# A change to a kernel

A Trainium2 kernel in Tile. Each change is traced through the code before it is run; then its result is given, and at the end why.

## The inputs

From the reference program:

~~~python
D_MODEL = 1024
BATCH = 1
SEQ = 1024
DEPTH = 1
DEC_BATCH = 1
DEC_SEQ = 32
PAST_LEN = 1024
CHUNK = 64
D_ATT = D_MODEL // 2
D_SSM = D_MODEL // 2
D_MIX = D_ATT + D_SSM
N_HEADS = D_ATT // 64
HEAD_DIM = 64
SSM_GROUP = 16
N_SSM_GROUPS = D_SSM // SSM_GROUP
STATE_DIM = 64
Q_BLOCK = 128
EPS = 1e-6
D_IN = 4 * D_ATT + 2 * D_SSM
kernel_name = 'hymba_s5_stickbreaking_stream_step'
~~~

The reference program's inputs, by name, type and shape:

~~~text
x_prompt: float32 [1, 1024, 1024]
x_sample: float32 [1, 32, 1024]
cache_k: float32 [1, 1, 1024, 8, 64]
cache_v: float32 [1, 1, 1024, 8, 64]
state_ssm_re: float32 [1, 1, 32, 64]
state_ssm_im: float32 [1, 1, 32, 64]
ln_g: float32 [1, 1024]
w_in: float32 [1, 1024, 3072]
ssm_a_re: float32 [1, 32, 64]
ssm_a_im: float32 [1, 32, 64]
ssm_log_dt: float32 [1, 32]
ssm_b_re: float32 [1, 32, 64, 16]
ssm_b_im: float32 [1, 32, 64, 16]
ssm_c_re: float32 [1, 32, 16, 64]
ssm_c_im: float32 [1, 32, 16, 64]
ssm_d: float32 [1, 512]
w_glu: float32 [1, 512, 512]
b_glu: float32 [1, 512]
g_att: float32 [1, 512]
g_ssm: float32 [1, 512]
w_out: float32 [1, 1024, 1024]
final_g: float32 [1024]
~~~

## The kernel

This version passes the check below. Parts that the changes do not touch are left out, as marked.

~~~python
import math
from contextlib import ExitStack
import concourse.bass as bass
import concourse.tile as tile
from concourse import mybir
from concourse._compat import with_exitstack
F32 = mybir.dt.float32
F32R = mybir.dt.float32r
BF = mybir.dt.bfloat16
I32 = mybir.dt.int32
AF = mybir.ActivationFunctionType
OP = mybir.AluOpType
D = 1024
TP = 1024
TS = 32
T = TP + TS
H = 8
KT = D // 128
EPS = 1e-6
TC = [(0, 256), (256, 384), (640, 416)]
NM = 416
NCH = 133
NB = 134
# ... lines 24 to 30 stand in the diff
               y_out, kT_out, vT_out, st_out):
    nc = tc.nc
    const = ctx.enter_context(tc.tile_pool(name="const", bufs=1))
    big = ctx.enter_context(tc.tile_pool(name="big", bufs=1))
    wst = ctx.enter_context(tc.tile_pool(name="wst", bufs=2))
    dram = ctx.enter_context(tc.tile_pool(name="dram", bufs=1, space=bass.MemoryType.DRAM))
    psum = ctx.enter_context(tc.tile_pool(name="psum", bufs=1, space=bass.MemoryType.PSUM))
    ctx.enter_context(tc.manual_schedule())
    def pt(tag, n):
        return psum.tile([128, 512], F32, name=tag, tag=tag, bufs=n)
    def p_pj():
        return pt("pj", 2)
    def p_z():
        return pt("z", 3)
    def p_tr():
        return pt("tr", 2)
    def p_pv():
        return pt("pv", 1)
    def act(out, in_, f=AF.Copy, **kw):
        nc.scalar.activation(out, in_, f, **kw)
    def tt(out, a, b, op, eng=None):
        (eng or nc.vector).tensor_tensor(out, a, b, op)
    def ts(out, a, s1, s2, o1, o2=None, eng=None):
        if o2 is None:
            (eng or nc.vector).tensor_scalar(out, a, s1, None, o1)
        else:
            (eng or nc.vector).tensor_scalar(out, a, s1, s2, o1, o2)
    lng = const.tile([128, KT], F32, name="lng")
    nc.sync.dma_start(lng, ln_g)
    xh = big.tile([128, KT, T], F32R, name="xh")
    xl = big.tile([128, KT, T], F32R, name="xl")
# ... lines 62 to 76 stand in the diff
    ident = const.tile([128, 128], F32, name="ident")
    identb = const.tile([128, 128], BF, name="identb")
    maskb = const.tile([128, 160], BF, name="maskb")
    ones = const.tile([128, 128], F32, name="ones")
    nc.vector.memset(ones, 1.0)
    gatt = const.tile([128, 4], F32, name="gatt")
    gssm = const.tile([128, 4], F32, name="gssm")
    bglu = const.tile([128, 4], F32, name="bglu")
    rsA = const.tile([128, 9], F32, name="rsA")
    rsS = const.tile([128, 9], F32, name="rsS")
    Q = {}
    def open_pair0():
        p0 = ctx.enter_context(tc.tile_pool(name="p0", bufs=1))
        Q["A"] = p0.tile([128, TP], F32R, name="qA")
        Q["K"] = p0.tile([128, TP], F32R, name="kA")
        qB[0] = p0.tile([128, TP], F32R, name="qB0")
        kB[0] = p0.tile([128, TP], F32R, name="kB0")
        kL[0] = p0.tile([128, TP], F32R, name="kL0")
        vS[0] = p0.tile([128, 8, 256], F32R, name="vS0")
        for nm in ("BDh", "BDl"):
            Q[nm] = p0.tile([128, 4, 128], F32R, name=nm)
            nc.gpsimd.memset(Q[nm].bitcast(F32), 0.0)
        Q["KSh"] = p0.tile([128, 4, TS], F32R, name="KSh")
        Q["KSl"] = p0.tile([128, 4, TS], F32R, name="KSl")
        Q["VS"] = p0.tile([TS, 4, 256], F32R, name="VS")
        Q["sqA"] = p0.tile([128, T], F32, name="sqA")
    qB, kB, kL, vS = {}, {}, {}, {}
    kvst = ctx.enter_context(tc.tile_pool(name="kvst", bufs=2))
    ssm_d = [dram.tile([128, T], F32, name=f"ssm_d{m}") for m in range(4)]
    att_d = [dram.tile([128, T], F32, name=f"att_d{m}") for m in range(4)]
    def rsqrt(out, src, inv_n, t1, t2):
        ts(t1, src, inv_n, EPS, OP.mult, OP.add)
# ... lines 109 to 112 left out
        ts(t2, t2, -0.5, 1.5, OP.mult, OP.add)
# ... lines 114 to 116 left out
    xin = tc.tile_pool(name="xin", bufs=1, side="right")
    xp = xin.__enter__()
    xr = {}
    def x_load(i):
        t0, n = TC[i]
        xr[i] = xp.tile([128, KT, n], F32, name=f"xr{i}")
        for k in range(0, KT, 4):
            nc.sync.dma_start(xr[i][:, k:k + 4], xTr[:, k:k + 4, t0:t0 + n])
    def x_split(i):
        t0, n = TC[i]
        for k in range(KT):
            c = xh[:, k, t0:t0 + n]
            act(c, xr[i][:, k, :n], scale=lng[:, k:k + 1])
            nc.vector.scalar_tensor_tensor(xl[:, k, t0:t0 + n], xr[i][:, k, :n], lng[:, k:k + 1], c,
                                           OP.mult, OP.subtract)
    def x_sq(i):
        sq = xr[i]
        act(sq, sq, AF.Square)
        tt(sq[:, 0:4], sq[:, 0:4], sq[:, 4:8], OP.add, nc.gpsimd)
        tt(sq[:, 0:2], sq[:, 0:2], sq[:, 2:4], OP.add)
        tt(sq[:, 0], sq[:, 0], sq[:, 1], OP.add)
    def x_rs(i):
        t0, n = TC[i]
        sq = xr[i]
        ps = p_z()
        nc.tensor.matmul(ps[:, :n], ones, sq[:, 0], start=True, stop=True)
        t1 = kvst.tile([128, NM], F32, name="kv_out")
        t2 = kvst.tile([128, NM], F32, name="kv_out")
        rsqrt(rsx[:, t0:t0 + n], ps[:, :n], 1.0 / D, t1[:, :n], t2[:, :n])
    x_load(0)
    w_load(0)
    x_load(1)
    x_load(2)
    nc.sync.dma_start(ident, consts_in[:, 0:128])
    cst = xp.tile([128, 160], F32, name="cst")
    nc.sync.dma_start(cst, consts_in[:, 128:288])
    nc.sync.dma_start(gatt, g_att)
    nc.sync.dma_start(gssm, g_ssm)
    nc.sync.dma_start(bglu, b_glu)
# ... lines 156 to 161 stand in the diff
            f[0] -= 1
        while later and later[0][0] <= 0:
            later.pop(0)[1]()
    def proj(ci, evac):
        wh, wl = hi_t.pop(ci), lo_t.pop(ci)
        for i, (t0, n) in enumerate(TC):
            ps = p_pj()
            for k in range(KT):
# ... lines 170 to 179 stand in the diff
        yield 0.0
        while later:
            yield 0.0
            run_later()
    def scaled(i, t0, n, ps, st):
        o = st.tile([128, NM], F32, name="kv_out")
        tt(o[:, :n], ps[:, :n], rsx[:, t0:t0 + n], OP.mult)
        return o
    def split_q(p, st):
        def evac(i, t0, n, ps):
            m = min(n, TP - t0)
            c = slice(t0, t0 + m)
            qo = scaled(i, t0, n, ps, st)
            qa, qb = Q["A"], qB[p % 2]
            act(qa[0:64, c], qo[0:64, :m])
            act(qb[64:128, c], qo[64:128, :m])
            tt(qa[64:128, c], qo[0:64, :m], qa[0:64, c], OP.subtract)
            tt(qb[0:64, c], qo[64:128, :m], qb[64:128, c], OP.subtract)
            if m < n:
                for hh in range(2):
                    r = slice(64 * hh, 64 * hh + 64)
                    s = 32 * (2 * (p % 2) + hh)
                    act(Q["BDh"][r, p, s:s + 32], qo[r, m:n])
                    tt(Q["BDl"][r, p, s:s + 32], qo[r, m:n], Q["BDh"][r, p, s:s + 32], OP.subtract)
        return evac
    def split_k(p, st):
        def evac(i, t0, n, ps):
            m = min(n, TP - t0)
            c = slice(t0, t0 + m)
            ko = scaled(i, t0, n, ps, st)
            nc.sync.dma_start(kT_out[p * 128:(p + 1) * 128, t0:t0 + n], ko[:, :n])
            ka, kb, kl = Q["K"], kB[p % 2], kL[p % 2]
            act(ka[0:64, c], ko[0:64, :m])
            act(kb[64:128, c], ko[64:128, :m])
            tt(kl[0:64, c], ko[0:64, :m], ka[0:64, c], OP.subtract)
            tt(kl[64:128, c], ko[64:128, :m], kb[64:128, c], OP.subtract)
            act(ka[64:128, c], ko[0:64, :m])
            act(kb[0:64, c], ko[64:128, :m])
            if m < n:
                act(Q["KSh"][:, p], ko[:, m:n])
                tt(Q["KSl"][:, p], ko[:, m:n], Q["KSh"][:, p], OP.subtract)
        return evac
    def split_v(p, st):
        def evac(i, t0, n, ps):
            vo = scaled(i, t0, n, ps, st)
            nc.sync.dma_start(vT_out[p * 128:(p + 1) * 128, t0:t0 + n], vo[:, :n])
            def fin():
                m = min(n, TP - t0)
                nb = m // 128
                pp = p_tr()
                for b in range(nb):
                    nc.tensor.transpose(pp[:, b * 128:(b + 1) * 128], vo[:, b * 128:(b + 1) * 128], ident)
                if m < n:
                    nc.tensor.transpose(pp[0:TS, nb * 128:(nb + 1) * 128], vo[:, m:n], ident)
                b0 = t0 // 128
# ... lines 235 to 241 stand in the diff
            act(dst[:, :, 192 * hh:192 * hh + 64], src[:, :, 64 * hh:64 * hh + 64])
        for hh in range(2):
            tt(dst[:, :, 64 + 64 * hh:128 + 64 * hh], src[:, :, 64 * hh:64 * hh + 64],
               dst[:, :, 192 * hh:192 * hh + 64], OP.subtract)
    def drain(g):
        for _ in g:
# ... lines 248 to 259 stand in the diff
            nc.vector.tensor_copy(identb, ident)
            nc.vector.tensor_copy(maskb, cst)
            xin.__exit__(None, None, None)
            y1 = s1.enter_context(tc.tile_pool(name="y1", bufs=1, side="right"))
            Y1["y"] = y1.tile([128, 4, T], F32, name="y_nat")
            Y1["sq"] = y1.tile([128, T], F32, name="sqS")
            Y1["g"] = y1.tile([128, 4, T], F32, name="tgs")
        s2 = s1.enter_context(ExitStack())
        ss = s2.enter_context(tc.tile_pool(name="ss", bufs=1))
        pin = ss.tile([128, 3, 16], F32, name="pin")
# ... lines 270 to 274 left out
        dst = ss.tile([128, 32], F32, name="dst")
        nc.sync.dma_start(dst, dsk)
# ... lines 277 to 283 left out
        def exp_(out, x, t1, t2):
            ts(t1, x, 1.4426950408889634, MAGIC, OP.mult, OP.add)
            ts(t1, t1, MAGIC, -126.0, OP.subtract, OP.max)
            ts(t1, t1, 127.0, None, OP.min)
            nc.vector.scalar_tensor_tensor(t2, t1, -0.693359375, x, OP.mult, OP.add)
            nc.vector.scalar_tensor_tensor(t2, t1, 2.12194440e-4, t2, OP.mult, OP.add)
            cs = [1.0 / math.factorial(i) for i in range(8, -1, -1)]
            ts(out, t2, cs[0], cs[1], OP.mult, OP.add)
            for c in cs[2:]:
                tt(out, out, t2, OP.mult)
                ts(out, out, c, None, OP.add)
            ts(t1, t1, 127.0, 8388608.0, OP.add, OP.mult)
# ... lines 296 to 298 left out
        def sincos(s_out, c_out, r, t1):
# ... lines 300 to 302 left out
            ts(t1, t1, math.pi / 2, None, OP.add)
            act(c_out, t1, AF.Sin)
        def cm(ore, oim, ar, ai, br, bi, t, eng=None):
            tt(ore, ar, br, OP.mult, eng)
            tt(t, ai, bi, OP.mult, eng)
            tt(ore, ore, t, OP.subtract, eng)
            tt(oim, ar, bi, OP.mult, eng)
            tt(t, ai, br, OP.mult, eng)
            tt(oim, oim, t, OP.add, eng)
        PW = ss.tile([128, 2, 16, 9], F32, name="PW")
        bb = ss.tile([128, 2, 16, 16], F32, name="bb")
        fin = ss.tile([128, 4, 16], F32, name="fin")
        m8, ph, pl = pv(), pv(), pv()
        def params():
# ... lines 317 to 322 left out
            ts(w1, ang, 1.0 / (2 * math.pi), MAGIC, OP.mult, OP.add)
            ts(w1, w1, MAGIC, None, OP.subtract)
# ... lines 325 to 327 left out
            for c in (c1, c2, c3):
                nc.vector.scalar_tensor_tensor(ang, w1, -c, ang, OP.mult, OP.add)
# ... lines 330 to 346 left out
            ts(w1, phi8, MAGIC, MAGIC, OP.add, OP.subtract)
            tt(phi8, phi8, w1, OP.subtract)
            ts(ph, phi8, MAGIC / 4096, MAGIC / 4096, OP.add, OP.subtract)
            tt(pl, phi8, ph, OP.subtract)
# ... lines 351 to 353 left out
            tt(den, w1, w2, OP.add)
            nc.vector.reciprocal(den, den)
            ts(ar1, PW[:, 0, :, 1], -1.0, None, OP.add)
# ... lines 357 to 359 left out
            tt(w1, w1, w2, OP.add)
# ... lines 361 to 363 left out
            tt(w1, w1, w2, OP.subtract)
# ... lines 365 to 370 left out
        def s_tables(m):
# ... lines 372 to 398 left out
            kb = kidx[:, None, :].to_broadcast([128, 4, NB])
# ... lines 400 to 411 left out
        def s_mats(m):
# ... lines 413 to 416 left out
            for r in range(2):
                pp = p_tr()
# ... lines 419 to 460 left out
        def s_states(m):
# ... lines 462 to 473 left out
            dec = ss.tile([128, 4, NB], F32, name="dec")
# ... lines 475 to 479 left out
            n1 = slice(1, NB)
# ... lines 481 to 501 left out
        def s_out(m):
# ... lines 503 to 525 left out
            nc.gpsimd.tensor_copy(Y1["y"][:, m, 0:TP].rearrange("p (n i) -> p i n", i=8), yj[:, ::-1, 0:128])
            nc.gpsimd.tensor_copy(Y1["y"][:, m, TP:T].rearrange("p (n i) -> p i n", i=8), yj[:, ::-1, 129:133])
        def gs_evac(m):
            def evac(i, t0, n, ps):
                zo = scaled(i, t0, n, ps, kvst)
                tg = Y1["g"][:, m, t0:t0 + n]
                act(tg, zo[:, :n], AF.Sigmoid)
                tt(tg, tg, zo[:, :n], OP.mult)
            return evac
        ev = {}
        def at_step(slot, k, f, *a):
            ev.setdefault((slot, k), []).append((f, a))
        def slot(i, g):
            for k, _ in enumerate(g):
                for f, a in ev.pop((i, k), []):
# ... lines 541 to 557 left out
        for m in range(4):
            slot(m, proj(U0 + m, u_evac(m)))
        slot(4, proj(GS0, gs_evac(0)))
        slot(5, proj(GS0 + 1, gs_evac(1)))
        nc.sync.dma_start(st_out, fin)
        s2.close()
        open_pair0()
        gl = s1.enter_context(tc.tile_pool(name="gl", bufs=1, side="right"))
# ... lines 566 to 568 left out
        def glu_w():
            for k in range(4):
                wgr = gl.tile([128, 512], F32, name="wgr", bufs=2)
                nc.sync.dma_start(wgr, w_glu[:, k])
                act(wgh[:, k], wgr)
                tt(wgl[:, k], wgr, wgh[:, k], OP.subtract)
        def glu_y(i):
# ... lines 576 to 579 left out
            tt(yl[:, :, :n], Y1["y"][:, :, t0:t0 + n], yh[:, :, :n], OP.subtract)
            YH[i] = yh, yl
        def glu(i):
            t0, n = TC[i]
            yh, yl = YH[i]
            for m in range(4):
                ps = p_z()
                for k in range(4):
                    for f, (a, b) in enumerate(((wgh, yh), (wgh, yl), (wgl, yh))):
                        nc.tensor.matmul(ps[:, :n], a[:, k, m * 128:(m + 1) * 128], b[:, k, :n],
                                         start=(k == 0 and f == 0), stop=(k == 3 and f == 2))
                sg = kvst.tile([128, NM], F32, name="kv_out")
                act(sg[:, :n], ps[:, :n], AF.Sigmoid, bias=bglu[:, m:m + 1])
                yv = Y1["y"][:, m, t0:t0 + n]
                tt(yv, yv, sg[:, :n], OP.mult)
                if m == 0:
                    tt(Y1["sq"][:, t0:t0 + n], yv, yv, OP.mult, nc.gpsimd)
                else:
                    tt(sg[:, :n], yv, yv, OP.mult, nc.gpsimd)
                    tt(Y1["sq"][:, t0:t0 + n], Y1["sq"][:, t0:t0 + n], sg[:, :n], OP.add, nc.gpsimd)
# ... lines 600 to 612 left out
        slot(6, proj(GS0 + 2, gs_evac(2)))
        slot(7, proj(GS0 + 3, gs_evac(3)))
        slot(8, proj(Q0, split_q(0, kvst)))
        slot(9, proj(Q0 + 1, split_k(0, kvst)))
        slot(10, proj(Q0 + 2, split_v(0, kvst)))
        def sums(rs, sq):
            pp = p_tr()
# ... lines 620 to 623 left out
            for b in range(9):
                n = min(128, T - 128 * b)
                nc.tensor.matmul(pp[:n, b:b + 1], sq[:, 128 * b:128 * b + n], ones[:, 0:1],
                                 start=True, stop=True)
            nc.vector.tensor_copy(s_[:, 0:8], pp[:, 0:8])
            nc.vector.tensor_copy(s_[0:TS, 8:9], pp[0:TS, 8:9])
            rsqrt(rs, s_, 1.0 / 512, a_, b_)
        sums(rsS, Y1["sq"])
    s3 = ctx.enter_context(ExitStack())
    at = s3.enter_context(tc.tile_pool(name="at", bufs=1))
    qB[1] = at.tile([128, TP], F32R, name="qB1")
    kB[1] = at.tile([128, TP], F32R, name="kB1")
    kL[1] = at.tile([128, TP], F32R, name="kL1")
    vS[1] = at.tile([128, 8, 256], F32R, name="vS1")
    NC_ = 2
    cbuf = [at.tile([128, CW], F32, name=f"cb{i}") for i in range(NC_)]
    for c in cbuf:
        nc.vector.memset(c[:, CW - 1:CW], 1.0)
    lastH = at.tile([128, 512], F32R, name="lastH")
    lastL = at.tile([128, 512], F32R, name="lastL")
    nc.vector.memset(lastH[:, 0:128].bitcast(F32), 0.0)
# ... lines 645 to 650 stand in the diff
    SC = 1.0 / 8.0
    def z_tile(mms, width, dst, mask):
        ps = p_z()
        for i, (a, b, nn) in enumerate(mms):
            nc.tensor.matmul(ps[:, :nn], a, b, start=(i == 0), stop=(i == len(mms) - 1 and mask is None))
        if mask is not None:
# ... lines 657 to 693 stand in the diff
        pend = None
        nblk = 2 * (j + 1)
        vs = vS[p % 2]
        cnt = [0]
        def pv_mm(blocks, wh, wl):
            for kb, c0 in blocks:
                for w in (wh, wl):
                    nc.tensor.matmul(pvt[:, 0:256], vs[:, kb, 128 * h:128 * h + 128], w[:, c0:c0 + 256],
                                     start=(cnt[0] == 0), stop=(cnt[0] == 2 * nblk - 1))
                    cnt[0] += 1
            return len(blocks) * 2 * 262 / 2.4
        for kp in range(j + 1):
            last = kp == j
            pp = p_tr()
            k0, k1 = 2 * kp, 2 * kp + 1
            if last:
                lay = [(bb_, k1, 128), (ba, k0, 256), (bb_, k0, 384)]
                blocks = [(k1, 0), (k0, 256)]
            else:
                lay = [(ba, k0, 0), (bb_, k0, 128), (ba, k1, 256), (bb_, k1, 384)]
                blocks = [(k0, 0), (k1, 256)]
            for b, kb, c0 in lay:
                nc.tensor.transpose(pp[:, c0:c0 + 128], b[:, 128 * kb:128 * kb + 128], ident)
            wh, wl = wt_split(pp, 128 if last else 0, 512, last)
            yield 121 * len(lay)
            if pend is not None:
                yield pv_mm(*pend)
            pend = (blocks, wh, wl)
        yield pv_mm(*pend)
        combine(pvt, h, 256, attT[p][64 * h:64 * h + 64, 256 * j:256 * j + 256])
        if h == 1 and j == 3:
            flags.add(f"att{p}")
        yield 0.0
    def combine(pvt, h, n, dst):
        main = slice(64 * h, 64 * h + 64)
        oth = slice(64 - 64 * h, 128 - 64 * h)
        tmp = at.tile([128, 256], F32, name="pv_tmp")
        act(tmp[main, :n], pvt[oth, :n])
        tt(dst, pvt[main, :n], tmp[main, :n], OP.add)
    def chain(*gs):
# ... lines 734 to 825 stand in the diff
            tt(s[:, c], a, a, OP.mult, nc.gpsimd)
        else:
            t = kvst.tile([128, NM], F32, name="kv_out")
            n = c.stop - c.start
# ... lines 830 to 840 stand in the diff
            nc.vector.scalar_tensor_tensor(a, a, gatt[:, p:p + 1], sg[:, :m], OP.mult, OP.mult)
            nc.sync.dma_start(att_d[p][:, t0:t0 + m], a)
            if m < n:
                nc.vector.tensor_copy(tgaS[:, p], sg[:, m:n])
        return evac
    def gate_sample(p):
        a = attS[:, p]
# ... lines 848 to 854 stand in the diff
    def need(f):
        yield f
    def weave(main, fill):
        wait = [None, False]
        def step():
            if wait[0] is not None:
                if wait[0] not in flags:
                    return None
                wait[0] = None
            try:
                c = next(fill)
            except StopIteration:
                wait[1] = True
                return None
            if isinstance(c, str):
                wait[0] = c
                return 0.0
            return c
        have = 0.0
        for c in main:
            if isinstance(c, str):
                while c not in flags:
                    assert step() is not None, c
                have = 0.0
                continue
            have = min(have + c * ratio[0], 4000.0)
            while have > 0 and not wait[1]:
                d = step()
                if d is None:
                    break
# ... lines 885 to 910 stand in the diff
    s3.close()
    with ExitStack() as s4:
        ou = s4.enter_context(tc.tile_pool(name="ou", bufs=2))
        gf = ou.tile([128, D], F32, name="gf", bufs=1)
        nc.sync.dma_start(gf, bass.AP(tensor=final_g.tensor, offset=final_g.offset, ap=[[0, 128], [1, D]]))
        def blk(b):
            return min(128, T - 128 * b), slice(128 * b, min(T, 128 * b + 128))
        O, X, S = {}, {}, {}
        def load(b):
            n, tsl = blk(b)
            O[b] = ou.tile([128, 8, 128], F32, name="o", bufs=3)
            for m in range(4):
                nc.sync.dma_start(O[b][:, 4 + m, :n], ssm_d[m][:, tsl])
            for m in range(4):
                nc.sync.dma_start(O[b][:, m, :n], att_d[m][:, tsl])
            X[b] = ou.tile([128, D], F32, name="xx", bufs=3)
            nc.sync.dma_start(X[b][:n], xn[tsl])
        def split(b):
            n, _ = blk(b)
            S[b] = ou.tile([128, 8, 128], F32R, name="oh"), ou.tile([128, 8, 128], F32R, name="ol")
            for h in (1, 0):
                c = slice(4 * h, 4 * h + 4)
                act(S[b][0][:, c, :n], O[b][:, c, :n])
                tt(S[b][1][:, c, :n], O[b][:, c, :n], S[b][0][:, c, :n], OP.subtract)
        load(0)
        load(1)
        split(0)
        for b in range(9):
            n, tsl = blk(b)
            if b + 2 < 9:
                load(b + 2)
            oh, ol = S.pop(b)
            xx = X.pop(b)
            y = ou.tile([128, D], F32, name="y")
            for hf in range(2):
                cs = slice(512 * hf, 512 * hf + 512)
                for br, rs in ((1, rsS), (0, rsA)):
                    ps = p_z() if br else p_pj()
                    for k in range(4):
                        kk = 4 * br + k
                        for f, (a, w) in enumerate(((oh, xh), (ol, xh), (oh, xl))):
                            nc.tensor.matmul(ps[:n], a[:, kk, :n], w[:, kk, cs],
                                             start=(k == 0 and f == 0), stop=(k == 3 and f == 2))
                    nc.vector.scalar_tensor_tensor(y[:n, cs], ps[:n], rs[:n, b:b + 1],
                                                   (xx if br else y)[:n, cs], OP.mult, OP.add)
# ... lines 956 to 958 left out
            sq = ou.tile([128, D], F32, name="sqy")
            nc.scalar.activation(sq[:n], y[:n], AF.Square, accum_out=s2_[:n, 0:1])
            rsqrt(s2_[:n, 1:2], s2_[:n, 0:1], 1.0 / D, s2_[:n, 2:3], s2_[:n, 3:4])
            nc.vector.scalar_tensor_tensor(y[:n], y[:n], s2_[:n, 1:2], gf[:n], OP.mult, OP.mult)
            nc.sync.dma_start(y_out[tsl], y[:n])
def _layout(i):
    import numpy as np
    f = np.float32
    A = {k: np.asarray(v) for k, v in i.items()}
    x = np.concatenate([A["x_prompt"][0], A["x_sample"][0]], 0)
    perm = np.concatenate([m * 128 + np.arange(128).reshape(8, 16).T.reshape(-1) for m in range(4)])
    w = A["w_in"][0]
# ... lines 971 to 976 left out
    w_in = np.stack([a.reshape(8, 128, 128).transpose(1, 0, 2) for a in order])
    w_glu = A["w_glu"][0][perm][:, perm].reshape(4, 128, 512).transpose(1, 0, 2)
    wo = A["w_out"][0]
    w_out = np.concatenate([wo[:512], wo[512:][perm]], 0).reshape(8, 128, 1024).transpose(1, 0, 2)
    col = lambda a: a.reshape(-1, 128).T
    pair = lambda a: a.reshape(16, 2, 64).transpose(1, 2, 0).reshape(128, 16)
    prm = np.stack([pair(A["ssm_a_re"][0]), pair(A["ssm_a_im"][0]),
                    pair(np.repeat(A["ssm_log_dt"][0][:, None], 64, 1))], 1)
    h0 = np.stack([pair(A["state_ssm_re"][0, 0]), pair(A["state_ssm_im"][0, 0])], 1)
    pairc = lambda a: a.reshape(16, 2, 64, 16).transpose(1, 2, 0, 3).reshape(128, 16, 16)
    bmat = np.stack([pairc(A["ssm_b_re"][0]), pairc(A["ssm_b_im"][0])], 1)
    ct = [A[n][0].transpose(0, 2, 1) for n in ("ssm_c_re", "ssm_c_im")]
# ... lines 989 to 993 left out
    dsk[112:128] = A["ssm_d"][0].reshape(32, 16).T
# ... lines 995 to 1000 left out
    return {
        "xT": x.T, "xn": x, "w_in": w_in, "ln_g": col(A["ln_g"][0]),
        "kcT": A["cache_k"][0, 0].reshape(1024, 512).T, "vc": A["cache_v"][0, 0].reshape(1024, 512),
        "w_glu": w_glu, "b_glu": col(A["b_glu"][0][perm]), "w_out": w_out,
        "g_att": col(A["g_att"][0]), "g_ssm": col(A["g_ssm"][0][perm]), "final_g": A["final_g"],
# ... lines 1006 to 1008 left out
_OUTS = [("y_out", (T, D)), ("kT_out", (512, T)), ("vT_out", (512, T)), ("st_out", (128, 4, 16))]
def kernel(**inputs):
    import numpy as np
    import concourse.bacc as bacc
    from concourse.bass_utils import run_bass_kernel_spmd
    nc = bacc.Bacc("TRN2", target_bir_lowering=False, num_devices=1)
    arrays, args = {}, []
    for name, a in _layout(inputs).items():
        a = np.ascontiguousarray(a)
        arrays[f"in_{name}"] = a
        args.append(nc.dram_tensor(f"in_{name}", a.shape, mybir.dt.from_np(a.dtype), kind="ExternalInput").ap())
    for name, shape in _OUTS:
        args.append(nc.dram_tensor(name, shape, F32, kind="ExternalOutput").ap())
# ... lines 1022 to 1024 left out
    y, kT, vT, st = (np.asarray(r[n]) for n, _ in _OUTS)
# ... lines 1026 to 1031 left out
~~~

## The check

Each version is built for the chip and then run in the instruction-level simulator with its race detector on. The run must end, and the outputs must be finite and agree with the reference within bounds. A version can fail by a data race, a semaphore race, a deadlock, NaN or inf, wrong values, a read of memory that it has not written, or a refusal by the build. The simulator fills memory that was never written with NaN and refuses most reads of bytes that still belong to an earlier tile. Tile gives a tile its slot at its first write; tiles of one tag take their slots in the order in which the code first writes them, while other ready work may be reordered; a deadlock over slots is found when the kernel is built.

## Change 1, to the kernel above

~~~diff
--- before.py
+++ after.py
@@ -24,7 +24,8 @@
 MAGIC = 12582912.0
 NEG = -1e30
 CW = 1057
-RATIO = (1.2, 1.5, 1.3, 0.8)
+RATIO = (0.55, 1.1, 1.1, 1.1, 1.1, 1.1, 1.1, 0.7)
+VIRT = 1500.0
 @with_exitstack
 def hymba_step(ctx, tc, xT, xn, w_in, ln_g, kcT, vc, w_glu, b_glu, w_out, g_att, g_ssm, final_g,
                prm, h0, bmat, cvec, cbd, dsk, consts_in,
@@ -62,15 +63,17 @@
     raw_t, hi_t, lo_t = {}, {}, {}
     NWC = 24
     def w_load(ci):
-        r = wst.tile([128, KT, 128], F32, name="w_raw", bufs=1)
-        nc.scalar.dma_start(r, w_in[ci])
+        r = wst.tile([128, KT // 2, 128], F32, name="w_raw", bufs=1)
+        nc.scalar.dma_start(r, w_in[ci // 2][:, KT // 2 * (ci % 2):KT // 2 * (ci % 2 + 1)])
         raw_t[ci] = r
     def w_split(ci, eng=None):
-        h = wst.tile([128, KT, 128], F32R, name="w_hi")
-        l = wst.tile([128, KT, 128], F32R, name="w_lo")
+        if ci % 2 == 0:
+            hi_t[ci // 2] = wst.tile([128, KT, 128], F32R, name="w_hi")
+            lo_t[ci // 2] = wst.tile([128, KT, 128], F32R, name="w_lo")
+        c = slice(KT // 2 * (ci % 2), KT // 2 * (ci % 2 + 1))
+        h, l = hi_t[ci // 2][:, c], lo_t[ci // 2][:, c]
         act(h, raw_t[ci])
         tt(l, raw_t.pop(ci), h, OP.subtract, eng or nc.gpsimd)
-        hi_t[ci], lo_t[ci] = h, l
     U0, GS0, Q0 = 0, 4, 8
     QKV = {0: 8, 1: 11, 2: 15, 3: 19}
     GA = {0: 14, 1: 18, 2: 22, 3: 23}
@@ -156,6 +159,8 @@
     w_split(0, nc.vector)
     w_load(1)
     x_split(0)
+    w_split(1, nc.vector)
+    w_load(2)
     later = []
     def run_later():
         for f in list(later):
@@ -170,10 +175,10 @@
                 for a, b, f in ((wh, xh, 0), (wh, xl, 1), (wl, xh, 2)):
                     nc.tensor.matmul(ps[:, :n], a[:, k], b[:, k, t0:t0 + n],
                                      start=(k == 0 and f == 0), stop=(k == KT - 1 and f == 2))
-                if k == 5 and i == 0 and ci + 1 < NWC:
-                    w_split(ci + 1)
-                if k == 2 and i == 1 and ci + 2 < NWC:
-                    w_load(ci + 2)
+                if i < 2 and k == 4 and ci + 1 < NWC:
+                    w_split(2 * ci + 2 + i)
+                if k == 1 and i and 2 * ci + 2 + i < 2 * NWC:
+                    w_load(2 * ci + 2 + i)
                 yield 3 * (n + 6) / 2.4
                 run_later()
             evac(i, t0, n, ps)
@@ -235,7 +240,7 @@
                 stack_v(vS[p % 2][:, b0:b0 + nb], pp[:, :nb * 128].rearrange("p (b c) -> p b c", b=nb))
                 if m < n:
                     stack_v(Q["VS"][:, p:p + 1], pp[0:TS, nb * 128:(nb + 1) * 128].rearrange("p (b c) -> p b c", b=1))
-            later.append([2, fin])
+            later.append([5, fin])
         return evac
     def stack_v(dst, src):
         for hh in range(2):
@@ -248,12 +253,13 @@
             pass
     def wout_gen():
         for k in range(KT):
-            r = wst.tile([128, D], F32, name="w_raw", bufs=1)
-            nc.scalar.dma_start(r, w_out[:, k])
-            yield 1500.0
-            act(xh[:, k, 0:D], r)
-            tt(xl[:, k, 0:D], r, xh[:, k, 0:D], OP.subtract, nc.gpsimd)
-            yield 1500.0
+            for c in (slice(0, 512), slice(512, 1024)):
+                r = wst.tile([128, 512], F32, name="w_raw", bufs=1)
+                nc.scalar.dma_start(r, w_out[:, k, c])
+                yield 900.0
+                act(xh[:, k, c], r)
+                tt(xl[:, k, c], r, xh[:, k, c], OP.subtract, nc.gpsimd)
+                yield 900.0
     with ExitStack() as s1:
         Y1 = {}
         def open_y1():
@@ -645,6 +651,8 @@
     nc.vector.memset(lastL[:, 0:128].bitcast(F32), 0.0)
     n_c = [0]
     attT = {}
+    flags = set()
+    ratio = [1.0]
     attS = at.tile([128, 4, TS], F32, name="attS")
     tgaS = at.tile([128, 4, TS], F32, name="tgaS")
     tga = {}
@@ -657,37 +665,50 @@
             nc.tensor.matmul(ps[:, width - mask.shape[1]:width], identb, mask, start=False, stop=True)
         act(dst[0], ps[:, :width], AF.Sigmoid, scale=-SC)
         act(dst[1], ps[:, :width], AF.Sigmoid, scale=SC)
-    def s1_tile(p, h, t):
-        n = 128 * (t + 1)
-        nm = 256 * (t // 2 + 1)
-        c = cbuf[n_c[0] % NC_]
+    def beta(n):
+        if n <= 512:
+            return at.tile([128, 512], F32, name="betaS", bufs=2)
+        return at.tile([128, CW - 1], F32, name="betaL", bufs=4)
+    def c_tile():
         n_c[0] += 1
-        be = at.tile([128, CW - 1], F32, name="beta", bufs=4)
+        return cbuf[n_c[0] % NC_]
+    def s1_unit(p, h, j, out):
         q = Q["A"] if h == 0 else qB[p % 2]
         k = Q["K"] if h == 0 else kB[p % 2]
         r = slice(64 * h, 64 * h + 64)
-        o = CW - 1 - n
-        qs = slice(128 * t, 128 * t + 128)
-        for s0 in range(0, nm, 512):
-            e = min(s0 + 512, nm)
-            w = min(e, n) - s0
-            mms = [(q[:, qs], k[:, s0:e], e - s0), (q[r, qs], kL[p % 2][r, s0:e], e - s0)]
-            z_tile(mms, w, (c[:, o + s0:o + s0 + w], be[:, s0:s0 + w]), maskb[:, 0:128] if s0 + w == n else None)
-            yield 2 * (e - s0 + 6) / 2.4 + 55
-        return c, be, n
+        nm = 256 * (j + 1)
+        fin = None
+        for t in (2 * j, 2 * j + 1):
+            n = 128 * (t + 1)
+            c, be = c_tile(), beta(n if t % 2 else n + 128)
+            out.append(be)
+            o = CW - 1 - n
+            qs = slice(128 * t, 128 * t + 128)
+            for s0 in range(0, nm, 512):
+                e = min(s0 + 512, nm)
+                w = min(e, n) - s0
+                mms = [(q[:, qs], k[:, s0:e], e - s0), (q[r, qs], kL[p % 2][r, s0:e], e - s0)]
+                z_tile(mms, w, (c[:, o + s0:o + s0 + w], be[:, s0:s0 + w]),
+                       maskb[:, 0:128] if s0 + w == n else None)
+                if fin is not None:
+                    s1_fin(*fin)
+                    fin = None
+                yield 2 * (e - s0 + 6) / 2.4 + 55
+            fin = c, be, n
+        s1_fin(*fin)
     def s1_fin(c, be, n):
         o = CW - 1 - n
         cc = c[:, o:CW - 1]
         nc.vector.tensor_tensor_scan(cc[:, ::-1], cc[:, ::-1], cc[:, ::-1], 1.0, OP.mult, OP.bypass)
         tt(be[:, :n], be[:, :n], c[:, o + 1:CW], OP.mult)
-    def wt_split(pp, c0, n, last=False):
+    def wt_split(pp, c0, n, last=False, nk=128):
         if last:
             wh, wl = lastH, lastL
         else:
             wh = at.tile([128, 512], F32R, name="wth", bufs=2)
             wl = at.tile([128, 512], F32R, name="wtl", bufs=2)
-        act(wh[:, c0:n], pp[:, c0:n])
-        tt(wl[:, c0:n], pp[:, c0:n], wh[:, c0:n], OP.subtract)
+        act(wh[:nk, c0:n], pp[:nk, c0:n])
+        tt(wl[:nk, c0:n], pp[:nk, c0:n], wh[:nk, c0:n], OP.subtract)
         return wh, wl
     def s3_unit(p, h, j, ba, bb_):
         pvt = p_pv()
@@ -734,92 +755,141 @@
         for g in gs:
             r = yield from g
         return r
-    prev = [None]
-    def attn(p):
-        attT[p] = at.tile([128, TP], F32, name="attT", bufs=2)
-        for h in range(2):
-            for j in range(4):
-                st = []
-                for t in (2 * j, 2 * j + 1):
-                    c, be, n = yield from s1_tile(p, h, t)
-                    if h == 0 and t == 7:
-                        flags.add(f"A{p}")
-                    if prev[0] is not None:
-                        g = prev[0]
-                        for i, x in enumerate(g):
-                            yield x
-                            if len(st) == 0 and i >= 2:
-                                break
-                        else:
-                            prev[0] = None
-                    s1_fin(c, be, n)
-                    st.append(be)
-                prev[0] = s3_unit(p, h, j, st[0], st[1])
-    def decode(qd):
-        if prev[0] is not None:
-            yield from prev[0]
-            prev[0] = None
-        c = cbuf[n_c[0] % NC_]
-        n_c[0] += 1
-        be = at.tile([128, CW - 1], F32, name="beta", bufs=4)
-        for seg in range(2):
-            mms = []
-            for pp_ in range(2):
-                p = 2 * qd + pp_
-                kr = at.tile([128, 512], F32, name="kc_raw")
-                nc.sync.dma_start(kr, kcT[p * 128:(p + 1) * 128, seg * 512:seg * 512 + 512])
-                kh = at.tile([128, 512], F32R, name="wth", bufs=2)
-                kl = at.tile([128, 512], F32R, name="wtl", bufs=2)
-                act(kh, kr)
-                tt(kl, kr, kh, OP.subtract)
-                mms += [(Q["BDh"][:, p], kh, 512), (Q["BDl"][:, p], kh, 512), (Q["BDh"][:, p], kl, 512)]
-            z_tile(mms, 512, (c[:, seg * 512:seg * 512 + 512], be[:, seg * 512:seg * 512 + 512]), None)
-            yield 6 * 216
+    def decode_s1(qd, out):
+        c, be = c_tile(), beta(CW - 1)
+        out.append(be)
+        raw = {}
+        def load(i):
+            p = 2 * qd + i % 2
+            raw[i] = at.tile([128, 512], F32, name="kc_raw")
+            nc.sync.dma_start(raw[i], kcT[p * 128:(p + 1) * 128, 512 * (i // 2):512 * (i // 2) + 512])
+        load(0)
+        yield 300.0
+        for i in range(4):
+            p = 2 * qd + i % 2
+            kh = at.tile([128, 512], F32R, name="wth", bufs=2)
+            kl = at.tile([128, 512], F32R, name="wtl", bufs=2)
+            kr = raw.pop(i)
+            act(kh, kr)
+            tt(kl, kr, kh, OP.subtract)
+            if i < 3:
+                load(i + 1)
+            yield 300.0
+            if i % 2 == 0:
+                ps = p_z()
+            bh, bl = Q["BDh"][:, p], Q["BDl"][:, p]
+            for n, (a, b) in enumerate(((bh, kh), (bl, kh), (bh, kl))):
+                nc.tensor.matmul(ps, a, b, start=(i % 2 == 0 and n == 0), stop=(i % 2 == 1 and n == 2))
+            if i % 2:
+                sg = slice(512 * (i // 2), 512 * (i // 2) + 512)
+                act(c[:, sg], ps, AF.Sigmoid, scale=-SC)
+                act(be[:, sg], ps, AF.Sigmoid, scale=SC)
+            yield 3 * 216.0
         mms = []
-        for pp_ in range(2):
-            p = 2 * qd + pp_
-            mms += [(Q["BDh"][:, p], Q["KSh"][:, p], 32), (Q["BDl"][:, p], Q["KSh"][:, p], 32), (Q["BDh"][:, p], Q["KSl"][:, p], 32)]
+        for p in (2 * qd, 2 * qd + 1):
+            bh, bl, kh, kl = Q["BDh"][:, p], Q["BDl"][:, p], Q["KSh"][:, p], Q["KSl"][:, p]
+            mms += [(bh, kh, 32), (bl, kh, 32), (bh, kl, 32)]
         z_tile(mms, 32, (c[:, 1024:1056], be[:, 1024:1056]), maskb[:, 128:160])
-        yield 7 * 55
+        yield 7 * 55.0
         s1_fin(c, be, CW - 1)
-        wT = []
+    def decode_s3(qd, be):
+        vst = vS[1]
+        raw = {}
+        def load(i):
+            g, p = i // 2, 2 * qd + i % 2
+            raw[i] = at.tile([128, 4, 128], F32, name="kc_raw")
+            nc.sync.dma_start(raw[i], vc[512 * g:512 * g + 512, p * 128:(p + 1) * 128]
+                              .rearrange("(b k) c -> k b c", k=128))
+        load(0)
+        yield 300.0
         for g in range(3):
+            nb = 4 if g < 2 else 1
+            nk = 128 if g < 2 else TS
             pp = p_tr()
+            for b in range(nb):
+                k0 = 512 * g + 128 * b
+                nc.tensor.transpose(pp[0:nk, b * 128:b * 128 + 128], be[:, k0:k0 + nk], ident)
+            wh, wl = wt_split(pp, 0, 128 * nb, nk=nk)
+            yield 121.0 * nb
             if g < 2:
-                for b in range(4):
-                    kb = 4 * g + b
-                    nc.tensor.transpose(pp[:, b * 128:b * 128 + 128], be[:, 128 * kb:128 * kb + 128], ident)
-                wh = at.tile([128, 512], F32R, name="wth", bufs=2)
-                wl = at.tile([128, 512], F32R, name="wtl", bufs=2)
-                act(wh, pp)
-                tt(wl, pp, wh, OP.subtract)
+                for i in (2 * g, 2 * g + 1):
+                    stack_v(vst[:, 4 * (i % 2):4 * (i % 2) + 4], raw.pop(i))
+                    if i < 3:
+                        load(i + 1)
+                    yield 300.0
+            pvt = p_pv()
+            for i in range(4):
+                pp_, h = divmod(i, 2)
+                for b in range(nb):
+                    v_ = (vst[:, 4 * pp_ + b] if g < 2 else Q["VS"][:, 2 * qd + pp_])[:, 128 * h:128 * h + 128]
+                    for n, w in enumerate((wh, wl)):
+                        nc.tensor.matmul(pvt[:, 32 * i:32 * i + 32], v_, w[0:nk, 128 * b + 32 * i:128 * b + 32 * i + 32],
+                                         start=(b == 0 and n == 0), stop=(b == nb - 1 and n == 1))
+            yield 8.0 * nb * 30
+            dst = attS[:, 2 * qd:2 * qd + 2]
+            tmp = at.tile([128, 2, 32], F32, name="pv_tmp")
+            pv4 = pvt[:, 0:128].rearrange("p (a h q) -> p h a q", h=2, q=32)
+            for h in range(2):
+                main, oth = slice(64 * h, 64 * h + 64), slice(64 - 64 * h, 128 - 64 * h)
+                act(tmp[main], pv4[oth, h])
+                o = dst[main] if g == 0 else tmp[main]
+                tt(o, pv4[main, h], tmp[main], OP.add)
+            if g:
+                tt(dst, dst, tmp, OP.add)
+            yield 200.0
+        flags.add(f"dec{qd}")
+    def pipeline():
+        units = []
+        for p in range(4):
+            for h in range(2):
+                units += [(p, h, j) for j in (3, 0, 2, 1)]
+            if p % 2:
+                units.append(("dec", p // 2))
+        live = []
+        def tail(u, out):
+            if u[0] == "dec":
+                yield from decode_s3(u[1], out[0])
             else:
-                nc.tensor.transpose(pp[0:TS, 0:128], be[:, 1024:1056], ident)
-                wh = at.tile([TS, 128], F32R, name="dwh2")
-                wl = at.tile([TS, 128], F32R, name="dwl2")
-                act(wh, pp[0:TS, 0:128])
-                tt(wl, pp[0:TS, 0:128], wh, OP.subtract)
-            wT.append((wh, wl))
-            yield 500
-        for pp_ in range(2):
-            p = 2 * qd + pp_
-            vst = vS[1]
-            for g in range(2):
-                vr = at.tile([128, 4, 128], F32, name="kc_raw")
-                nc.sync.dma_start(vr, vc[512 * g:512 * g + 512, p * 128:(p + 1) * 128]
-                                  .rearrange("(b k) c -> k b c", k=128))
-                stack_v(vst[:, 4 * g:4 * g + 4], vr)
-            for h in range(2):
-                hs = 32 * (2 * pp_ + h)
-                pvt = p_pv()
-                for kb in range(9):
-                    g, b = divmod(kb, 4)
-                    for i, w in enumerate(wT[g]):
-                        v_ = vst[:, kb, 128 * h:128 * h + 128] if kb < 8 else Q["VS"][:, p, 128 * h:128 * h + 128]
-                        nc.tensor.matmul(pvt[:, 0:TS], v_, w[:, b * 128 + hs:b * 128 + hs + 32],
-                                         start=(kb == 0 and i == 0), stop=(kb == 8 and i == 1))
-                yield 18 * 55
-                combine(pvt, h, TS, attS[64 * h:64 * h + 64, p])
+                yield from s3_unit(*u, *out)
+        for i, u in enumerate(units + [None, None]):
+            out = []
+            if u is None:
+                first = iter(())
+                n1 = 0
+            elif u[0] == "dec":
+                first = decode_s1(u[1], out)
+                n1 = 10
+            else:
+                p, h, j = u
+                if (h, j) == (0, 3):
+                    yield f"qkv{p}"
+                    attT[p] = at.tile([128, TP], F32, name="attT", bufs=2)
+                ratio[0] = RATIO[2 * p + h]
+                first = s1_unit(p, h, j, out)
+                n1 = 2 * (1 + j // 2)
+            second, n3 = iter(()), 0
+            if len(live) == 2 or u is None:
+                v = live.pop(0)
+                second = tail(*v)
+                n3 = 11 if v[0][0] == "dec" else v[0][2] + 3
+            a = b = 0
+            e1 = e3 = False
+            yield VIRT
+            while not (e1 and e3):
+                if not e1 and (e3 or a * n3 <= b * n1):
+                    a += 1
+                    x = next(first, None)
+                    e1 = x is None
+                else:
+                    b += 1
+                    x = next(second, None)
+                    e3 = x is None
+                if x is not None:
+                    yield x
+            if u is not None:
+                live.append((u, out))
+                if u[0] != "dec" and u[1:] == (0, 1):
+                    flags.add(f"A{u[0]}")
     def add_sq(p, c, a):
         s = Q["sqA"]
         if p == 0:
@@ -830,11 +900,18 @@
             tt(t[:, :n], a, a, OP.mult, nc.gpsimd)
             tt(s[:, c], s[:, c], t[:, :n], OP.add, nc.gpsimd)
     def ga_evac(p, st):
+        if p == 3:
+            tga[3] = wst.tile([128, TP], F32, name="tga", tag="w_hi")
         def evac(i, t0, n, ps):
             m = min(n, TP - t0)
             zo = scaled(i, t0, n, ps, st)
             sg = st.tile([128, NM], F32, name="kv_out")
             act(sg[:, :n], zo[:, :n], AF.Sigmoid)
+            if p == 3:
+                tt(tga[3][:, t0:t0 + m], sg[:, :m], zo[:, :m], OP.mult)
+                if m < n:
+                    tt(tgaS[:, p], sg[:, m:n], zo[:, m:n], OP.mult)
+                return
             tt(sg[:, :n], sg[:, :n], zo[:, :n], OP.mult)
             a = attT[p][:, t0:t0 + m]
             add_sq(p, slice(t0, t0 + m), a)
@@ -848,7 +925,6 @@
         add_sq(p, slice(TP, T), a)
         nc.vector.scalar_tensor_tensor(a, a, gatt[:, p:p + 1], tgaS[:, p], OP.mult, OP.mult)
         nc.sync.dma_start(att_d[p][:, TP:T], a)
-    flags = set()
     def flag(f):
         flags.add(f)
         yield 0.0
@@ -885,26 +961,24 @@
                 have -= d
         while not wait[1]:
             assert step() is not None or wait[1]
-    ratio = [1.0]
-    def set_ratio(r):
-        ratio[0] = r
-        yield 0.0
-    fills, mains = [], []
-    for p in range(4):
-        if p < 3:
-            b = QKV[p + 1]
-            if p == 2:
-                fills += [need("dec0")]
-            fills += [proj(b, split_v(p + 1, kvst)), need(f"A{p}"), proj(b + 1, split_q(p + 1, kvst)),
-                      proj(b + 2, split_k(p + 1, kvst)), flag(f"qkv{p + 1}")]
-        fills += [need(f"att{p}"), proj(GA[p], ga_evac(p, kvst))]
-        mains += [need(f"qkv{p}"), set_ratio(RATIO[p])]
+    fills = []
+    for p in range(3):
+        b = QKV[p + 1]
+        if p:
+            fills += [need(f"att{p - 1}"), proj(GA[p - 1], ga_evac(p - 1, kvst))]
         if p == 2:
-            mains += [decode(0), flag("dec0")]
-        mains += [attn(p)]
+            fills += [need("dec0")]
+        fills += [proj(b, split_v(p + 1, kvst)), need(f"A{p}"), proj(b + 1, split_q(p + 1, kvst)),
+                  proj(b + 2, split_k(p + 1, kvst)), flag(f"qkv{p + 1}")]
+    fills += [need("att2"), proj(GA[2], ga_evac(2, kvst)), proj(GA[3], ga_evac(3, kvst)), wout_gen()]
     flags.add("qkv0")
-    fills.append(wout_gen())
-    weave(chain(*mains, decode(1)), chain(*fills))
+    weave(pipeline(), chain(*fills))
+    for t0 in range(0, TP, 256):
+        c = slice(t0, t0 + 256)
+        a = attT[3][:, c]
+        add_sq(3, c, a)
+        nc.vector.scalar_tensor_tensor(a, a, gatt[:, 3:4], tga[3][:, c], OP.mult, OP.mult)
+        nc.sync.dma_start(att_d[3][:, c], a)
     for p in range(4):
         gate_sample(p)
     sums(rsA, Q["sqA"])
~~~

### Trace

1. Hunks in order.
- `RATIO` becomes 8 entries; `VIRT` is new.
- `w_load`/`w_split` work on half chunks: `w_raw` is [128,4,128], `w_hi`/`w_lo` tiles are made at even indices.
- The prologue adds `w_split(1)` and `w_load(2)`.
- `proj` moves its split and load steps; the `fin` delay goes from 2 to 5.
- `wout_gen` works in 512-column halves.
- `flags` and `ratio` move up.
- `s1_tile` becomes `s1_unit`; tags `betaS` (2) and `betaL` (4) replace `beta`; `wt_split` gains `nk`.
- `attn`/`decode` become `decode_s1`, `decode_s3` and `pipeline`, with unit order `(3, 0, 2, 1)`.
- `ga_evac(3)` writes `tga[3]` in tag `w_hi`; the fills are reordered; a final loop gates `attT[3]`.
- `s3_unit` and `combine` are not in any hunk.

2. Half-chunk indices. Before the first projection, halves 0 and 1 are split and 2 is loaded. In `proj(0)`: i=0,k=4 splits 2; i=1,k=1 loads 3; i=1,k=4 splits 3; i=2,k=1 loads 4. `proj(1)` then splits 4. `proj(22)` loads 47 and stops at 48; `proj(23)` loads nothing. The fills run 11,12,13,14,15,16,17,18,19,20,21,22,23, in sequence. Every half is split before `hi_t.pop(ci)`. With one `w_raw` slot, each load follows the split that empties it. Closed.

3. `tga[3]` in tag `w_hi`. `ga_evac(3, kvst)` is called when the list is built, long before use, but the slot is given at first write, in `proj(23)`'s first evac. By then chunk 22 is consumed, and 23 holds the other slot. Both are 4 KiB. Closed by the first-write rule.

4. `betaL` demand: unit j=3 holds two, j=2 writes two while j=3 is consumed: 4. The decode adds one at a time when only j=2's two are live, and the next pair's j=3 makes 3. It fits.

5. `betaS` demand. Unit (p,h,1) starts while `tail` consumes (p,h,0), so its first `act(dst[1], ...)` needs a slot whose readers come later in the code. For j=0, all reads are in the one group of transposes `(bb_, k1, 128), (ba, k0, 256), (bb_, k0, 384)`; those depend on old beta contents and a `tr` slot, not on the new beta. For (p,1,0) against (p,0,1), with a `fin` in between, the second group of transposes needs the `tr` buffer of an earlier tile, freed by ScalarE copies that stand after the blocked activation. If other ready work may move ahead, these resolve; under `manual_schedule` with a strict ScalarE order, a `fin` in between could close a cycle. This stays a possible fault, not a certain one.

6. Completion flags. `s3_unit` still ends with `if h == 1 and j == 3: flags.add(f"att{p}")`. Before the change j ran 0,1,2,3, so j=3 was the last. Now `units += [(p, h, j) for j in (3, 0, 2, 1)]` makes j=3 the first of head 1. Does `att0` then appear before head 1's other blocks are combined?

7. Pair 0, head 1 by hand. A unit's tail runs two units later. (0,1,3) is consumed while u=(0,1,2); there `att0` is set. (0,1,0) is consumed at u=(0,1,1). (0,1,2) is consumed at u=(1,0,3), and (0,1,1) at u=(1,0,0). So when `att0` is set, rows 64:128 of `attT[0]` are written in columns 768:1024 only.

8. Is there another gate on the reader? The fills are `proj(11), need("A0"), proj(12), proj(13), flag("qkv1"), need("att0"), proj(14, ga_evac(0))`. The pipeline demands `qkv1` at u=(1,0,3), and `weave` steps the fill until that flag. After it, `need("att0")` is met already, so `proj(14)` starts at once. If the fill reached `qkv1` sooner, `proj(14)` would start sooner still.

9. Does budget keep the reader behind by luck? Take the latest start: `have = 0.0` at `qkv1`. `proj(14)` costs 8 × 3 × 262/2.4 = 2620 for i=0 and 8 × 3 × 390/2.4 = 3900 for i=1, so evac i=1 is emitted once 6520 is spent. With `ratio[0] = RATIO[2] = 1.1`, u=(1,0,3) yields VIRT 1500, four segments of 487 (1947), and the j=2 tail: transposes 484+484+363 and three `pv_mm` of 437, about 2640. The total is 6088, times 1.1 = 6697. Then u=(1,0,0) yields VIRT first, 1650 more, before any step of the (0,1,1) tail: 8347 against 6520. No unmet need stands inside `proj(14)`, and the 4000 cap does not bind since the budget is spent as it comes.

10. What that evac reads. i=1 is `TC[1] = (256, 384)`, so `a = attT[p][:, 256:640]`, all 128 partitions. `add_sq(0, ...)` runs `tt(s[:, c], a, a, OP.mult, nc.gpsimd)` on it. Rows 64:128, columns 256:512 are written only by `combine(pvt, 1, 256, attT[0][64:128, 256:512])` of unit (0,1,1), which is traced later. Tile orders accesses by the traced sequence; it cannot make a read wait for a later-traced write. Those bytes have had no write under this tile; they are fresh or belong to an earlier tile of memory freed by `s2.close()` or `s1`. The read is of unwritten data.

11. The i=0 evac reads columns 0:256; (0,1,0) was combined at u=(0,1,1), before the `qkv1` demand, so under the latest start it closes. Columns 512:640 belong to j=2, combined at the end of u=(1,0,3), which is close to the 6520 mark; nothing more is needed there.

12. The same flag also guards `vS[0]`: `split_v(2)` may start after `proj(14)`. It needs the rest of `proj(14)` first, by which time the (0,1,1) tail may be done. Even if that holds, step 10 stands.

13. Remaining places, briefly. `decode_s3` uses `vS[1]` after pair 1's tails: dec is consumed at the second unit of p=2, and `need("dec0")` precedes `split_v(3)`, so that order holds. `VS` has 32 partitions and `w[0:nk]` with `nk=32` matches. In `decode_s1`, `ps` is one bank shared by six matmuls as one group, start at n=0 and stop at the last. In `decode_s3`, column groups are run one after another, each complete before the next start flag; the Trainium skill's PSUM page says a start clears the bits and not the data of the bank, so finished groups keep their values. Closed.

14. Weighing. The stale `j == 3` test in `s3_unit` is met on the trace order itself, independent of engine timing, at `ga_evac(0)`'s second chunk. The `betaS` question of step 5 is only possible and rests on the builder. The forecast is a read of `attT[0]` bytes not yet written; NaN in the squares would be the same fault seen later.

Verdict before the run: it reads memory that it has not written, or goes out of bounds (chance of passing: 5 in 100).

### Result

The version deadlocked.

~~~text
DeadlockException: Deadlock detected!
Tile kc_raw_4186 (needed by I-4187, InstDMACopy from kernel.py::765) is waiting for a slot of tag 'kc_raw' (without tag= or offset=, a tile's tag is its name) of pool 'at' (bufs=1); all of that tag's slots are held by kc_raw_4156.
Tile wth_4182 (needed by I-4184, InstActivation from kernel.py::51) is waiting for a slot of tag 'wth' (without tag= or offset=, a tile's tag is its name) of pool 'at' (bufs=2); all of that tag's slots are held by wth_4134, wth_4175.
If the tiles on a line above must be live at the same time, raise bufs= for their tag or give some of them another tag.
  line 1096, in kernel: with tile.TileContext(nc) as tc:
~~~

## Trying a fix

The trace missed this. While decode_s1 is woven with the tail of (p,1,2), n1 = 10 and n3 = 5 place wt_split(kp=0), decode i=0, wt_split(kp=1), then decode i=1. wth_4134 and wth_4175 are kp=0 and kp=1; I-4184 needs wth_4182 for i=1. PE gets that step's matmuls before pv_mm(kp=0), which would free wth_4134. I-4184 is also a reader of kc_raw_4156, so load(2), kc_raw_4186, waits too. The new interleaving set it off. The decode needs storage apart from wth and wtl. Third buffers cost 4 KiB where the tiles leave under 1 KiB; betaL has a spare slot there, and 1056 columns hold both halves. Separately, steps 6 to 10 find att{p} set early; the last tail is j == 1.

~~~diff
--- before.py
+++ after.py
@@ -743,5 +743,5 @@
         yield pv_mm(*pend)
         combine(pvt, h, 256, attT[p][64 * h:64 * h + 64, 256 * j:256 * j + 256])
-        if h == 1 and j == 3:
+        if h == 1 and j == 1:
             flags.add(f"att{p}")
         yield 0.0
@@ -768,6 +768,6 @@
         for i in range(4):
             p = 2 * qd + i % 2
-            kh = at.tile([128, 512], F32R, name="wth", bufs=2)
-            kl = at.tile([128, 512], F32R, name="wtl", bufs=2)
+            hl = at.tile([128, CW - 1], F32R, name="betaL", bufs=4)
+            kh, kl = hl[:, 0:512], hl[:, 512:1024]
             kr = raw.pop(i)
             act(kh, kr)
~~~

During the decode, betaL holds two tiles of (p,1,2), then the decode's beta and one split tile: at most four, and each split tile's readers precede the next request. No space is added. Setting att{p} after the j == 1 tail closes the early read and still precedes every demand for qkv. The delayed fill shifts the deferred fin steps, whose tr buffers could block against betaS as in step 5; that and the unrun decode_s3 are the main risks. Chance of passing: 73 in 100.

The patched version passed the check.

The pass shows that the cycle of slots is gone. The patch cures the fault for the check and keeps the interleave; it was not run on a chip. The `j == 1` hunk was not tested alone. The 1 KiB figure leans on left-out lines. "The decode needs storage apart from wth and wtl" is too wide: only the split in `decode_s1` got it, and `decode_s3` still takes both tags through `wt_split`. "precedes every demand for qkv" is false: `att0` follows the demand for `qkv1` and precedes that for `qkv2`.

## Why change 1 failed

A tile keeps its slot until its last access in the code's order, so a writer must not need a slot whose freeing access itself waits, directly or through other work, for that writer. Here the freeing read, `pv_mm` of kp=0, stands behind the writer's own reader in the PE order. This follows from the order of the code and the message. Before the change, `yield from prev[0]` emptied the tail before `decode` took its tiles.

The early flag breaks another rule: a read waits only for writes traced before it.

On a chip. The build stops while the instructions are being ordered, so no program exists and nothing reaches a chip.

The trace in hindsight. Step 13 went wrong. It closed `decode_s1` on its PSUM group and never counted `wth`; step 1 did not list the tag among the shared ones either. Steps 4 and 5 counted `betaL` and `betaS` across overlapping units, and the same count on `kh = at.tile([128, 512], F32R, name="wth", bufs=2)` would have shown the cycle.

Steps 6 to 10 recount correctly (6088, 6697, 6520), and the patched version changes the test to `j == 1`. The early read is a second fault by traced order, but no run reached it. Step 14 was wrong to rank it first: the build stopped before any read. The `betaS` doubt of step 5 does not show in the message, and the patched version passes with the `betaS` code untouched.

To carry over. When two generators that were run one after the other are interleaved, step the interleave by hand and count the live tiles of each tag they share, including a tile kept pending over a yield. Compare that peak with `bufs` and, where the peak is larger, check whether the freeing read waits for the waiting tile's writer, by the order of one engine or through a chain of waits.
